# A change to a kernel

A Trainium2 kernel in Tile for eight cores. Each change is traced through the code before it is run; then its result is given, and at the end why.

## The inputs

From the reference program:

~~~python
D_MODEL = 1024
BATCH = 1
SEQ = 512
DEPTH = 1
D_A = 1024
CONV_A = 3
D_B = 1024
CONV_B = 31
D_C = 1024
N_HEADS_C = 8
HEAD_C = D_C // N_HEADS_C
CHUNK = 128
N_BRANCH = 3
SPLITS = (D_A, 2 * D_A, 3 * D_A, 3 * D_A + D_B, 3 * D_A + 2 * D_B, 3 * D_A + 2 * D_B + 2 * D_C)
D_IN = 3 * D_A + 2 * D_B + 2 * D_C + N_BRANCH * D_MODEL
N_GROUPS_MOE = 4
EXPERTS_PER_GROUP = 8
N_EXPERTS = N_GROUPS_MOE * EXPERTS_PER_GROUP
TOP_K = 2
D_FF_EXPERT = 512
MOE_BLOCK = 128
RMS_EPS = 1e-6
LN_EPS = 1e-5
kernel_name = "hybrid_conv_gmlp_hmoe_encoder"
_drawn_inputs = setup_float32
def setup_float32(seed: int = 0) -> dict:
    key = jax.random.key(0)
    ks = jax.random.split(key, 26)
    def nrm(k, shape, scale):
        return jax.random.normal(k, shape, jnp.float32) * scale
    def gain(k, shape):
        return 1.0 + 0.02 * jax.random.normal(k, shape, jnp.float32)
    L, D = DEPTH, D_MODEL
    return {
        "x": nrm(ks[0], (BATCH, SEQ, D), 1.0),
        "norm_mix": gain(ks[1], (L, D)),
        "w_in": nrm(ks[2], (L, D, D_IN), D ** -0.5),
        "conv_a": nrm(ks[3], (L, CONV_A, D_A), CONV_A ** -0.5),
        "w_a_out": nrm(ks[4], (L, D_A, D), D_A ** -0.5),
        "conv_b": nrm(ks[5], (L, CONV_B, D_B), CONV_B ** -0.5),
        "ln_b_g": gain(ks[6], (L, D_B)),
        "ln_b_b": nrm(ks[7], (L, D_B), 0.02),
        "w_b_out": nrm(ks[8], (L, D_B, D), D_B ** -0.5),
        "ln_c_g": gain(ks[9], (L, D_C)),
        "ln_c_b": nrm(ks[10], (L, D_C), 0.02),
        "w_s": nrm(ks[11], (L, N_HEADS_C, CHUNK, CHUNK), CHUNK ** -0.5),
        "b_s": gain(ks[12], (L, N_HEADS_C, CHUNK)),
        "w_c_out": nrm(ks[13], (L, D_C, D), D_C ** -0.5),
        "w_o": nrm(ks[14], (L, D, D), D ** -0.5),
        "norm_ffn": gain(ks[15], (L, D)),
        "w_group": nrm(ks[16], (L, D, N_GROUPS_MOE), D ** -0.5),
        "b_group": nrm(ks[17], (L, N_GROUPS_MOE), 0.01),
        "w_router": nrm(ks[18], (L, D, N_EXPERTS), D ** -0.5),
        "b_router": nrm(ks[19], (L, N_EXPERTS), 0.01),
        "w1": nrm(ks[20], (L, N_EXPERTS, D, D_FF_EXPERT), D ** -0.5),
        "w3": nrm(ks[21], (L, N_EXPERTS, D, D_FF_EXPERT), D ** -0.5),
        "w2": nrm(ks[22], (L, N_EXPERTS, D_FF_EXPERT, D), D_FF_EXPERT ** -0.5),
        "norm_final": gain(ks[23], (D,)),
    }
def setup_float32(seed=0):
    import zlib
    import numpy as np
    out = dict(_drawn_inputs(seed))
    spreads = {}
    factors = {'ln_b_g': 14.351,
     'ln_b_b': 16.005,
     'ln_c_g': 17.052,
     'ln_c_b': 17.515,
     'b_s': 16.673,
     'b_group': 23.65,
     'b_router': 19.996,
     'norm_final': 8.436,
     'norm_ffn': 4.401}
    for name, (base, spread) in spreads.items():
        noise = np.random.default_rng([zlib.crc32(name.encode()), seed]).standard_normal(out[name].shape)
        drawn = base * np.exp(spread * noise) if base else spread * noise
        out[name] = __import__('jax').numpy.asarray(drawn.astype(out[name].dtype))
    for name, factor in factors.items():
        out[name] = (out[name] * factor).astype(out[name].dtype)
    return out
def setup_inputs():
    return {k: jnp.asarray(v).astype(jnp.bfloat16) for k, v in setup_float32(0).items()}
~~~

## The kernel

This version passes the check below.

~~~python
import concourse.bass as bass
import concourse.tile as tile
from concourse import mybir
DT = mybir.dt
F32, F32R, BF16, F16, U32, I32 = DT.float32, DT.float32r, DT.bfloat16, DT.float16, DT.uint32, DT.int32
AF = mybir.ActivationFunctionType
ALU = mybir.AluOpType
AX = mybir.AxisListType
PSUM = bass.MemoryType.PSUM
GROUPS = [list(range(8))]
D = 1024
T = 512
FF = 512
NCH = 4
CORES = ("core_a", "core_b", "hbm")
def input_shard_spec():
    return {
        "conv_a": (None, None, CORES),
        "conv_b": (None, None, CORES),
        "w_a_out": (None, None, CORES),
        "w_b_out": (None, None, CORES),
        "w_c_out": (None, None, CORES),
        "w_o": (None, None, CORES),
        "ln_b_g": (None, CORES),
        "ln_b_b": (None, CORES),
        "ln_c_g": (None, CORES),
        "ln_c_b": (None, CORES),
        "w_s": (None, CORES, None, None),
        "b_s": (None, CORES, None),
        "w_group": (None, CORES, None),
        "w_router": (None, CORES, None),
    }
def kernel(tc, ins, outs):
    nc = tc.nc
    out = outs[0]
    pools = []
    def pool(**kw):
        p = tc.tile_pool(**kw)
        pools.append(p)
        return p.__enter__()
    const = pool(name="const", bufs=1)
    scr = pool(name="scr", bufs=1)
    ps = pool(name="ps", bufs=7, space=PSUM)
    psf = pool(name="psf", bufs=1, space=PSUM)
    dram = pool(name="dram", bufs=1, space=bass.MemoryType.DRAM)
    KB = 1024
    OFS = dict(ZC=0, ZA=8, ZB=16, hT=24, diag=40, LG=132, Y0=0, Y1=4, OF0=16, OF1=64, X2s=8, MT0=124, MT1=128, X2=140,
               xe=32, ye0=20, ye1=22, ye2=68, ye3=70, w1_3=40, w3_3=48, w2_3=56, zero=73,
               xt=84, junk0=92, junk1=94, rsd=96, onesf=98, hident=98.5, fill=99)
    for g in range(3):
        for i, n in enumerate(("w1", "w3", "w2")):
            OFS[f"{n}_{g}"] = 76 + 24 * g + 8 * i
    OFS["w2_2"] = 24
    ORDER = ["val", "gate", "v", "u", "xa", "ca", "ba", "ga", "gc", "gb"]
    for i, n in enumerate(ORDER):
        OFS["w_" + n] = 55.5 + 4 * (i % 5)
        OFS["raw_" + n] = 100 + 2 * i
    WOF = dict(vraw=16.5, RSB=0, RSB2=2, v=4, vn=6, u=8, val=10, sg=12, zp=14, gt=4, zc=10, zt=12, xa=6, tp=16.5, t0=20.75,
               zn=18.75, sh=4, th=8, t_ga=22.75, t_gc=24.75, t_gb=26.75, macc=14, tmp=16.5, tmp2=18.75, x2T=10, S=18.75,
               sa0=0, sa1=2, ac0=4, ac1=5, yc_in=28.75, ya_in=29.75, yb_in=30.75, m16_0=6, m16_1=6.5, x2b=7, of0=12, of1=12.5, og0=0, og1=1, acc=28.75, prod0=20.75, prod1=22.75, prod2=24.75, prod3=26.75, pair=14, iota=8, islot=9, x2q=16.5, xer=22.75)
    wk = pool(name="wk", bufs=1)
    def wt(shape, dtype, name):
        return wk.tile(shape, dtype, name=name, offset=int(WOF[name] * KB))
    ov = pool(name="ov", bufs=1)
    def big(shape, dtype, name):
        return ov.tile(shape, dtype, name=name, offset=int(OFS[name] * KB))
    def bank(shape, dtype=F32):
        return ps.tile(shape, dtype, tag="bank", name="bank")
    pid = nc.sync.partition_id()
    pid_v = nc.vector.partition_id()
    ctx = nc.allow_non_contiguous_dma(reason="weight column slices")
    ctx.__enter__()
    sched = tc.manual_schedule()
    sched.__enter__()
    xt = big([128, NCH, D], BF16, "xt")
    xin = ins["x"][0].rearrange("(c p) d -> p c d", p=128)
    w_in = ins["w_in"][0].rearrange("(k p) n -> p k n", p=128)
    BL = dict(xa=0, ba=1, ca=2, val=3, gate=4, u=5, v=6, ga=7, gb=8, gc=9)
    wraw, wr = {}, {}
    def load_x(c):
        nc.sync.dma_start(out=xt[:, c, :], in_=xin[:, c, :])
    def load_w(nme):
        w = big([128, 8, 128], BF16, "raw_" + nme)
        nc.sync.dma_start(out=w[:], in_=w_in[:, :, bass.ds(pid * 128 + BL[nme] * 1024, 128)])
        wraw[nme] = w
    def conv_w(nme, eng=None):
        r = big([128, 8, 128], F32R, "w_" + nme)
        if eng is None:
            nc.gpsimd.tensor_copy(out=r[:], in_=wraw[nme][:])
        else:
            nc.scalar.activation(out=r[:], in_=wraw[nme][:], func=AF.Copy)
        wr[nme] = r
    g8 = const.tile([8, 128], BF16, name="g8")
    rows = const.tile([46, 128], BF16, name="rows")
    nc.sync.dma_start(out=g8[:], in_=ins["norm_mix"][0].rearrange("(k p) -> k p", p=128))
    load_x(0)
    load_x(1)
    load_x(2)
    load_x(3)
    load_w("val")
    nc.sync.dma_start(out=rows[0:31, :], in_=ins["conv_b"][0])
    load_w("gate")
    load_w("v")
    wsb = const.tile([128, 128], BF16, name="wsb")
    bs_row = const.tile([1, 128], BF16, name="bs_row")
    identf = const.tile([128, 128], F32, name="identf")
    nc.gpsimd.memset(identf[:], 1.0)
    nc.gpsimd.affine_select(out=identf[:], in_=identf[:], pattern=[[-1, 128]], compare_op=ALU.is_equal,
                            fill=0.0, base=0, channel_multiplier=1)
    nhalf = const.tile([128, NCH], F32, name="nhalf")
    nc.vector.memset(nhalf[:], -0.5)
    warm = const.tile([128, 1], F32, name="warm")
    nc.scalar.activation(out=warm[:], in_=nhalf[:, 0:1], func=AF.Gelu_apprx_tanh)
    identb = const.tile([128, 128], BF16, name="identb")
    nc.vector.tensor_copy(out=identb[:], in_=identf[:])
    onesb = const.tile([128, 128], BF16, name="onesb")
    nc.gpsimd.memset(onesb[:], 1.0)
    onesf = big([128, 128], F32, "onesf")
    nc.gpsimd.memset(onesf[:], 1.0)
    ident2 = const.tile([128, 128], BF16, name="ident2")
    nc.vector.tensor_scalar_mul(out=ident2[:], in0=identf[:], scalar1=2.0)
    hident = big([128, 128], F32, "hident")
    nc.vector.tensor_scalar_mul(out=hident[:], in0=identf[:], scalar1=0.5)
    def inv_sqrt(dst, src):
        nc.gpsimd.tensor_tensor(out=dst, in0=src, in1=nhalf[:, 0:src.shape[1]], op=ALU.pow)
    for lo_, n, src in (
        (31, 3, ins["conv_a"][0]),
        (34, 1, ins["ln_c_g"][:, :]),
        (35, 1, ins["ln_c_b"][:, :]),
        (36, 1, ins["ln_b_g"][:, :]),
        (37, 1, ins["ln_b_b"][:, :]),
        (38, 8, ins["norm_ffn"][0].rearrange("(k p) -> k p", p=128)),
    ):
        nc.gpsimd.dma_start(out=rows[lo_:lo_ + n, :], in_=src)
    pfill = psf.tile([128, T], F32, name="pfill")
    ofill = big([128, T], BF16, "fill")
    nc.vector.memset(ofill[:], 1.0)
    def fill(n, src=None):
        src = ofill[:] if src is None else src
        for _ in range(n):
            nc.tensor.matmul(pfill[:, 0:src.shape[1]], lhsT=src[:, 0:128], rhs=src, start=True, stop=True)
    zp = wt([128, T + 32], F32R, "zp")
    nc.gpsimd.memset(zp[:, 0:16].bitcast(F32), 0.0)
    nc.gpsimd.memset(zp[:, 16 + T:].bitcast(F32), 0.0)
    AGP = "R p f -> S p R f"
    lc_sa = const.tile([128, 8, 2 * NCH], F32, name="lc_sa")
    lb_sa = const.tile([128, 8, 2 * NCH], F32, name="lb_sa")
    ZC = big([128, 8, T], F16, "ZC")
    ZA = big([128, 8, T], F16, "ZA")
    ZB = big([128, 8, T], F16, "ZB")
    MT = [big([128, 8, 256], F16, f"MT{h}") for h in range(2)]
    LG = big([128, 8, NCH, 37], F32, "LG")
    X2 = big([128, 8, NCH, 128], BF16, "X2")
    block = tc.collective(replica_groups=GROUPS, sems=9,
                          shared_outs=[t[:] for t in (lc_sa, lb_sa, ZC, ZA, ZB, *MT, LG, X2)])
    cc = block.__enter__()
    s0, sl, sc, sa_, sb, *sm_, r0, r1 = cc.sems
    def gather_channels(dst, src, sem):
        return cc.remote_dma_broadcast_einops(dst[:], src[:], remote_sem=sem, repeat="R (a k) f -> S (R a) k f",
                                              sizes={"k": 8})
    ss = const.tile([128, NCH], F32, name="ss")
    rs = const.tile([128, NCH], F32, name="rs")
    gmix = const.tile([128, 8], F32, name="gmix")
    cv = const.tile([128, 46], F32, name="cv")
    p = bank([128, 8], BF16)
    nc.tensor.transpose(p[:], g8[:], identb[0:8, 0:8])
    nc.vector.tensor_copy(out=gmix[:], in_=p[:])
    fill(2)
    hT = big([128, 8, T], F32R, "hT")
    p_val = bank([128, T])
    pxt = {}
    def x_transpose(c):
        if c == 3:
            ts = [bank([128, 4, 128], BF16) for i in range(2)]
        else:
            t = bank([128, 8, 128], BF16)
            ts = [t[:, 0:4], t[:, 4:8]]
        for k in range(8):
            nc.tensor.transpose(ts[k // 4][:, k % 4, :], xt[:, c, k * 128:(k + 1) * 128], identb[:])
        pxt[c] = ts if c == 3 else t
    def x_square(c):
        junk = big([128, D], BF16, f"junk{c % 2}")
        nc.scalar.activation(out=junk[:], in_=xt[:, c, :], func=AF.Square, accum_out=ss[:, c:c + 1])
    def x_chunk(c):
        cs = slice(c * 128, (c + 1) * 128)
        if c == 3:
            nc.vector.tensor_mul(out=hT[:, 0:4, cs], in0=pxt[c][0][:],
                                 in1=gmix[:, 0:4].unsqueeze(2).to_broadcast((128, 4, 128)))
            for k in range(4, 8):
                nc.scalar.activation(out=hT[:, k, cs], in_=pxt[c][1][:, k - 4, :], func=AF.Copy, scale=gmix[:, k:k + 1])
        else:
            nc.vector.tensor_mul(out=hT[:, :, cs], in0=pxt[c][:], in1=gmix[:].unsqueeze(2).to_broadcast((128, 8, 128)))
    def half(nme, p, h):
        for k in range(8):
            nc.tensor.matmul(p[:, h * 256:(h + 1) * 256], lhsT=wr[nme][:, k, :], rhs=hT[:, k, h * 256:(h + 1) * 256],
                             start=k == 0, stop=k == 7)
    x_transpose(0)
    x_transpose(1)
    x_square(0)
    x_chunk(0)
    x_square(1)
    x_chunk(1)
    x_transpose(2)
    x_transpose(3)
    fill(2)
    p_cv = bank([128, 46], BF16)
    nc.tensor.transpose(p_cv[:], rows[:], identb[0:46, 0:46])
    fill(2)
    x_square(2)
    x_chunk(2)
    x_square(3)
    conv_w("val")
    nc.scalar.activation(out=cv[:], in_=p_cv[:], func=AF.Copy)
    x_chunk(3)
    nc.gpsimd.tensor_scalar(out=rs[:], in0=ss[:], scalar1=1.0 / D, scalar2=1e-6, op0=ALU.mult, op1=ALU.add)
    inv_sqrt(rs[:], rs[:])
    half("val", p_val, 0)
    half("val", p_val, 1)
    conv_w("gate")
    xs = const.tile([128, NCH, 128], BF16, name="xs")
    def proj(nme, ks=range(8), p=None):
        p = bank([128, T]) if p is None else p
        for k in ks:
            nc.tensor.matmul(p[:], lhsT=wr[nme][:, k, :], rhs=hT[:, k, :], start=k == 0, stop=k == 7)
        return p
    def allgather(dst, src, pat):
        with tc.collective(replica_groups=GROUPS, shared_outs=[dst], sems=1) as cc:
            (recv,) = cc.sems
            inc = cc.remote_dma_broadcast_einops(dst, src, remote_sem=recv, repeat=pat)
            cc.wait_inc(recv, inc, acquire=[dst])
    def ln_finish(sa, nme):
        sm = const.tile([128, 2 * NCH], F32, name=nme + "_sm")
        nc.vector.tensor_reduce(out=sm[:], in_=sa[:].rearrange("p r f -> p f r"), axis=AX.X, op=ALU.add)
        m2 = const.tile([128, NCH], F32, name=nme + "_m2")
        nc.vector.scalar_tensor_tensor(out=m2[:], in0=sm[:, 0:NCH], scalar=1.0 / D / D, in1=sm[:, 0:NCH],
                                       op0=ALU.mult, op1=ALU.mult)
        rstd = const.tile([128, NCH], F32, name=nme + "_rstd")
        nc.vector.scalar_tensor_tensor(out=rstd[:], in0=sm[:, NCH:], scalar=1.0 / D, in1=m2[:], op0=ALU.mult,
                                       op1=ALU.subtract)
        nc.vector.tensor_scalar(out=rstd[:], in0=rstd[:], scalar1=0.0, scalar2=1e-5, op0=ALU.max, op1=ALU.add)
        inv_sqrt(rstd[:], rstd[:])
        mv = const.tile([128, NCH], F32, name=nme + "_mv")
        nc.vector.tensor_scalar_mul(out=mv[:], in0=sm[:, 0:NCH], scalar1=1.0 / D)
        return mv, rstd
    def sumsq(dst, src):
        sq = scr.tile([128, 128], F32, name="sq", tag="sq")
        nc.vector.scalar_tensor_tensor(out=sq[:], in0=src, scalar=1.0, in1=src, op0=ALU.mult, op1=ALU.mult,
                                       accum_out=dst)
    diag = big([128, 31, 128], F32R, "diag")
    NPE = 25
    todo = list(range(NPE))
    def diags(n, eng):
        for _ in range(min(n, len(todo))):
            k = todo.pop(0)
            if eng is nc.vector:
                nc.vector.tensor_scalar_mul(out=diag[:, k, :], in0=hident[:], scalar1=cb[:, k:k + 1])
            else:
                nc.scalar.activation(out=diag[:, k, :], in_=hident[:], func=AF.Copy, scale=cb[:, k:k + 1])
    load_w("u")
    nc.sync.dma_start(out=wsb[:], in_=ins["w_s"][0, 0])
    nc.sync.dma_start(out=bs_row[:], in_=ins["b_s"][0])
    for nme in ("xa", "ca", "ba", "ga", "gc", "gb"):
        load_w(nme)
    conv_w("v")
    rsd = big([128, NCH, 128], F32, "rsd")
    nc.vector.tensor_mul(out=rsd[:], in0=identf[:].unsqueeze(1).to_broadcast((128, NCH, 128)),
                         in1=rs[:].unsqueeze(2).to_broadcast((128, NCH, 128)))
    nc.vector.tensor_copy(out=xs[:], in_=xt[:, :, bass.ds(pid_v * 128, 128)])
    p_rs = bank([128, T])
    nc.tensor.matmul(p_rs[:], lhsT=onesf[:], rhs=rsd[:].rearrange("p c f -> p (c f)"), start=True, stop=True)
    cb, ca_w, gffn = cv[:, 0:31], cv[:, 31:34], cv[:, 38:46]
    lcg, lcb, lbg, lbb = (cv[:, i:i + 1] for i in (34, 35, 36, 37))
    diags(3, nc.vector)
    diags(4, nc.scalar)
    RSB = wt([128, T], F32, "RSB")
    nc.scalar.activation(out=RSB[:], in_=p_rs[:], func=AF.Copy)
    conv_w("u")
    conv_w("xa")
    diags(4, nc.vector)
    val = wt([128, T], F32, "val")
    nc.vector.tensor_mul(out=val[:], in0=p_val[:], in1=RSB[:])
    diags(5, nc.scalar)
    p = proj("gate")
    diags(1, nc.vector)
    sg = wt([128, T], F32, "sg")
    nc.vector.tensor_mul(out=sg[:], in0=p[:], in1=RSB[:])
    nc.scalar.activation(out=sg[:], in_=sg[:], func=AF.Tanh, scale=0.5)
    diags(2, nc.vector)
    nc.vector.scalar_tensor_tensor(out=zp[:, 16:16 + T], in0=sg[:], scalar=1.0, in1=val[:], op0=ALU.add, op1=ALU.mult)
    diags(3, nc.scalar)
    p = proj("v")
    diags(1, nc.vector)
    vraw = wt([128, T], F32, "vraw")
    nc.vector.tensor_mul(out=vraw[:], in0=p[:], in1=RSB[:])
    nc.scalar.activation(out=vraw[:], in_=vraw[:], func=AF.Gelu_apprx_tanh)
    diags(5, nc.vector)
    diags(5, nc.scalar)
    conv_w("ca")
    conv_w("ba")
    conv_w("ga")
    cbh = const.tile([128, 31 - NPE], F32, name="cbh")
    nc.vector.tensor_scalar_mul(out=cbh[:], in0=cb[:, NPE:], scalar1=0.5)
    acc = wt([128, T], F32, "acc")
    prod = [wt([128, T], F32, f"prod{i}") for i in range(28 - NPE)]
    def tap(k):
        return zp[:, 1 + k:1 + k + T].bitcast(F32), cbh[:, k - NPE:k - NPE + 1]
    for k in range(28, 31):
        src, w = tap(k)
        if k == 28:
            nc.vector.tensor_scalar_mul(out=acc[:], in0=src, scalar1=w)
        else:
            nc.vector.scalar_tensor_tensor(out=acc[:], in0=src, scalar=w, in1=acc[:], op0=ALU.mult, op1=ALU.add)
    def product(i):
        q = prod[i]
        src, w = tap(NPE + i)
        nc.scalar.activation(out=q[:], in_=src, func=AF.Copy, scale=w)
        if i:
            nc.gpsimd.tensor_add(out=prod[0][:], in0=prod[0][:], in1=q[:])
    product(0)
    product(1)
    pz = bank([128, T])
    def taps(lo_, hi_):
        for k in range(lo_, hi_):
            nc.tensor.matmul(pz[:], lhsT=diag[:, k, :], rhs=zp[:, 1 + k:1 + k + T], start=k == 0, stop=k == NPE - 1)
    def to_tokens(dst, src, st, hook=None):
        p = bank([128, NCH, 128])
        for c in range(NCH):
            nc.tensor.transpose(p[:, c, :], src[:, c * 128:(c + 1) * 128], identf[:])
        for c in range(NCH):
            nc.scalar.activation(out=dst[:, c, :], in_=p[:, c, :], func=AF.Copy, accum_out=st[:, c:c + 1])
            sumsq(st[:, NCH + c:NCH + c + 1], dst[:, c, :])
            if hook is not None and c == 2:
                hook()
    taps(0, 8)
    v = wt([128, NCH, 128], F32, "v")
    lc_st = const.tile([128, 2 * NCH], F32, name="lc_st")
    to_tokens(v, vraw, lc_st)
    ybuf = dram.tile([T, D], BF16, name="ybuf")
    zero0 = const.tile([128, 256], BF16, name="zero")
    nc.gpsimd.memset(zero0[:], 0.0)
    zero2 = const.tile([128, 256], BF16, name="zero2")
    def zero_rows(c):
        zero = zero0 if c == 0 else zero2
        nc.sync.dma_start(out=ybuf[c * 128:(c + 1) * 128, :].rearrange("p (a f) -> p a f", a=4),
                          in_=zero[:].unsqueeze(1).to_broadcast((128, 4, 256)))
    wo = {}
    def load_wo(nme, after=False):
        t = const.tile([128, 8, 128], BF16, name=nme)
        if after:
            nc.gpsimd.memset(t[:, 0, 0:1], 0.0)
        nc.sync.dma_start(out=t[:], in_=ins[nme][0].rearrange("(p k) n -> p k n", k=8))
        wo[nme] = t
    WX = {n: ins[n][0].rearrange("e (k p) f -> e p k f", p=128) for n in ("w1", "w3", "w2")}
    W1, W3, W2 = {}, {}, {}
    WD = dict(w1=W1, w3=W3, w2=W2)
    def load_expert(nme, g, after=False):
        shape = [128, 4, D] if nme == "w2" else [128, 8, FF]
        t = big(shape, BF16, f"{nme}_{g}")
        if after:
            nc.gpsimd.memset(t[:, 0, 0:1], 0.0)
        nc.sync.dma_start(out=t[:], in_=WX[nme][bass.ds(pid + 8 * g, 1)].rearrange("o p k f -> (o p) k f"))
        WD[nme][g] = t
    def load_part(nme, g, lo_, hi_, after=False):
        if g not in WD[nme]:
            WD[nme][g] = big([128, 8, FF], BF16, f"{nme}_{g}")
        t = WD[nme][g][:, lo_:hi_, :]
        if after:
            nc.gpsimd.memset(t[:, 0, 0:1], 0.0)
        nc.sync.dma_start(out=t, in_=WX[nme][bass.ds(pid + 8 * g, 1), :, lo_:hi_, :].rearrange("o p k f -> (o p) k f"))
    def load_w2(g, lo_, hi_, after=False):
        if g not in W2:
            W2[g] = big([128, 4, D], BF16, f"w2_{g}")
        t = W2[g][:, :, lo_:hi_]
        if after:
            nc.gpsimd.memset(t[:, 0, 0:1], 0.0)
        nc.sync.dma_start(out=t, in_=WX["w2"][bass.ds(pid + 8 * g, 1), :, :, lo_:hi_].rearrange(
            "o p k f -> (o p) k f"))
    inc = cc.remote_dma_broadcast_einops(lc_sa[:], lc_st[:], remote_sem=s0, repeat=AGP)
    cc.wait_inc(s0, inc, acquire=[lc_sa[:]])
    pw = bank([128, 128], BF16)
    nc.tensor.transpose(pw[:], wsb[:], identb[:])
    wsT = const.tile([128, 128], F32R, name="wsT")
    nc.vector.tensor_copy(out=wsT[:], in_=pw[:])
    wsTb = const.tile([128, 128], BF16, name="wsTb")
    nc.vector.tensor_copy(out=wsTb[:], in_=pw[:])
    load_expert("w1", 0)
    load_wo("w_c_out", True)
    product(2)
    load_wo("w_a_out")
    load_wo("w_b_out")
    load_wo("w_o")
    wgr_b = const.tile([128, 36], BF16, name="wgr_b")
    nc.sync.dma_start(out=wgr_b[:, 0:4], in_=ins["w_group"][0])
    nc.sync.dma_start(out=wgr_b[:, 4:36], in_=ins["w_router"][0])
    bias_b = const.tile([128, 36], BF16, name="bias_b")
    nc.sync.dma_start(out=bias_b[:, 0:4], in_=ins["b_group"][0].partition_broadcast(128))
    nc.sync.dma_start(out=bias_b[:, 4:36], in_=ins["b_router"][0].partition_broadcast(128))
    zero_rows(0)
    taps(8, 20)
    p2 = bank([128, 2, 128])
    nc.tensor.matmul(p2[:, 0, :], lhsT=onesb[:], rhs=wsTb[:], start=True, stop=True)
    nc.tensor.matmul(p2[:, 1, :], lhsT=onesb[0:1, :], rhs=bs_row[:], start=True, stop=True)
    taps(20, NPE)
    nc.vector.tensor_add(out=acc[:], in0=acc[:], in1=prod[0][:])
    zc = wt([128, T], F32, "zc")
    nc.vector.tensor_add(out=zc[:], in0=pz[:], in1=acc[:])
    vm, vr = ln_finish(lc_sa, "lc")
    hb = const.tile([128, 2], F32, name="hb")
    nc.vector.tensor_scalar_mul(out=hb[:], in0=cv[:, 36:38], scalar1=0.5)
    hbg, hbb = hb[:, 0:1], hb[:, 1:2]
    tp = wt([128, T + 2], F32, "tp")
    nc.vector.memset(tp[:, 0:1], 0.0)
    nc.vector.memset(tp[:, T + 1:], 0.0)
    ya_in = wt([128, T], F16, "ya_in")
    yb_in = wt([128, T], F16, "yb_in")
    G = {}
    def gate(nme, p):
        t = wt([128, T], F32, "t_" + nme)
        nc.vector.tensor_mul(out=t[:], in0=p[:], in1=RSB[:])
        nc.scalar.activation(out=t[:], in_=t[:], func=AF.Tanh, scale=0.5)
        G[nme] = t
    p_u = proj("u", range(0, 4))
    zt = wt([128, NCH, 128], F32, "zt")
    lb_st = const.tile([128, 2 * NCH], F32, name="lb_st")
    to_tokens(zt, zc, lb_st, lambda: nc.vector.memset(zero2[:], 0.0))
    zero_rows(1)
    proj("u", range(4, 8), p_u)
    inc_l = cc.remote_dma_broadcast_einops(lb_sa[:], lb_st[:], remote_sem=sl, repeat=AGP)
    load_expert("w3", 0)
    load_w2(0, 0, 512)
    vn = wt([128, NCH, 128], F32R, "vn")
    for c in range(NCH):
        nc.vector.tensor_scalar(out=vn[:, c, :], in0=v[:, c, :], scalar1=vm[:, c:c + 1], scalar2=vr[:, c:c + 1],
                                op0=ALU.subtract, op1=ALU.mult)
    rct = const.tile([128, 128], F32, name="rct")
    nc.scalar.activation(out=rct[:], in_=p2[:, 0, :], func=AF.Copy, scale=lcb)
    nc.vector.tensor_add(out=rct[:], in0=rct[:], in1=p2[:, 1, :])
    RSB2 = wt([128, T], F32, "RSB2")
    nc.vector.tensor_mul(out=RSB2[:], in0=RSB[:], in1=RSB[:])
    u = wt([128, T], F32, "u")
    nc.vector.tensor_mul(out=u[:], in0=p_u[:], in1=RSB[:])
    nc.scalar.activation(out=u[:], in_=u[:], func=AF.Gelu_apprx_tanh)
    nc.scalar.activation(out=warm[:], in_=warm[:], func=AF.Exp)
    conv_w("gc")
    p_xa = proj("xa")
    pc = bank([128, NCH, 128])
    for c in range(NCH):
        nc.tensor.matmul(pc[:, c, :], lhsT=vn[:, c, :], rhs=wsT[:], start=True, stop=True)
    xa = wt([128, T], F32, "xa")
    nc.vector.tensor_mul(out=xa[:], in0=p_xa[:], in1=RSB2[:])
    p = proj("ca")
    cc.wait_inc(sl, inc_l, acquire=[lb_sa[:]])
    zm, zr = ln_finish(lb_sa, "lb")
    gt = wt([128, NCH, 128], F32, "gt")
    nc.vector.scalar_tensor_tensor(out=gt[:], in0=pc[:], scalar=lcg,
                                   in1=rct[:].unsqueeze(1).to_broadcast((128, NCH, 128)), op0=ALU.mult, op1=ALU.add)
    yc_in = wt([128, T], F16, "yc_in")
    nc.vector.tensor_mul(out=yc_in[:], in0=gt[:].rearrange("p c f -> p (c f)"), in1=u[:])
    inc_c = gather_channels(ZC, yc_in, sc)
    conv_w("gb")
    zn = wt([128, NCH, 128], F32, "zn")
    for c in range(NCH):
        nc.vector.tensor_scalar(out=zn[:, c, :], in0=zt[:, c, :], scalar1=zm[:, c:c + 1], scalar2=zr[:, c:c + 1],
                                op0=ALU.subtract, op1=ALU.mult)
    nc.vector.tensor_mul(out=tp[:, 1:1 + T], in0=p[:], in1=xa[:])
    p_ba = proj("ba")
    pzn = bank([128, T])
    for c in range(NCH):
        nc.tensor.transpose(pzn[:, c * 128:(c + 1) * 128], zn[:, c, :], identf[:])
    t0 = wt([128, T], F32, "t0")
    nc.vector.tensor_scalar_mul(out=t0[:], in0=tp[:, 0:T], scalar1=ca_w[:, 0:1])
    nc.vector.scalar_tensor_tensor(out=t0[:], in0=tp[:, 1:1 + T], scalar=ca_w[:, 1:2], in1=t0[:],
                                   op0=ALU.mult, op1=ALU.add)
    p_ga = proj("ga")
    sh = wt([128, T], F32, "sh")
    th = wt([128, T], F32, "th")
    nc.scalar.activation(out=sh[:], in_=pzn[:], func=AF.Identity, scale=hbg, bias=hbb)
    nc.scalar.activation(out=th[:], in_=pzn[:], func=AF.Tanh, scale=hbg, bias=hbb)
    nc.vector.scalar_tensor_tensor(out=yb_in[:], in0=th[:], scalar=1.0, in1=sh[:], op0=ALU.add, op1=ALU.mult)
    inc_b = gather_channels(ZB, yb_in, sb)
    nc.vector.scalar_tensor_tensor(out=t0[:], in0=tp[:, 2:2 + T], scalar=ca_w[:, 2:3], in1=t0[:],
                                   op0=ALU.mult, op1=ALU.add)
    nc.vector.tensor_mul(out=t0[:], in0=t0[:], in1=RSB[:])
    nc.vector.tensor_mul(out=ya_in[:], in0=p_ba[:], in1=t0[:])
    inc_a = gather_channels(ZA, ya_in, sa_)
    load_part("w1", 1, 0, 4, True)
    load_w2(0, 512, 1024)
    gate("ga", p_ga)
    gate("gc", proj("gc"))
    gate("gb", proj("gb"))
    cc.wait_inc(sc, inc_c, acquire=[ZC[:]])
    cc.wait_inc(sb, inc_b, acquire=[ZB[:]])
    cc.wait_inc(sa_, inc_a, acquire=[ZA[:]])
    upper = const.tile([128, 128], BF16, name="upper")
    nc.gpsimd.affine_select(out=upper[:], in_=onesb[:], pattern=[[1, 128]], compare_op=ALU.is_ge,
                            fill=0.0, base=0, channel_multiplier=-1)
    iota = wt([128, 512], F16, "iota")
    nc.gpsimd.iota(out=iota[:], pattern=[[1, 512]], base=1, channel_multiplier=0,
                   allow_small_or_imprecise_dtypes=True)
    meta = const.tile([128, NCH, 3], F16, name="meta")
    nc.gpsimd.iota(out=meta[:, :, 0], pattern=[[128, NCH]], base=0, channel_multiplier=1,
                   allow_small_or_imprecise_dtypes=True)
    nc.gpsimd.memset(meta[:, :, 2], 1.0)
    eps6 = const.tile([128, 1], F32, name="eps6")
    nc.gpsimd.memset(eps6[:], 1e-6)
    ones1 = const.tile([128, 1], F32, name="ones1")
    nc.gpsimd.memset(ones1[:], 1.0)
    gofs = const.tile([1, NCH], BF16, name="gofs")
    nc.gpsimd.iota(out=gofs[:], pattern=[[512, NCH]], base=0, channel_multiplier=0,
                   allow_small_or_imprecise_dtypes=True)
    islot = wt([128, 512], F16, "islot")
    nc.gpsimd.iota(out=islot[:], pattern=[[512, 4], [1, 128]], base=1, channel_multiplier=0,
                   allow_small_or_imprecise_dtypes=True)
    tokf = const.tile([128, NCH], F32, name="tokf")
    nc.gpsimd.iota(out=tokf[:], pattern=[[128, NCH]], base=1, channel_multiplier=1,
                   allow_small_or_imprecise_dtypes=True)
    gw = const.tile([128, 36], F32, name="gw")
    nc.vector.tensor_scalar_mul(out=gw[:], in0=wgr_b[:], scalar1=gffn[:, bass.ds(pid_v, 1)])
    biasf = const.tile([128, 36], F32, name="biasf")
    nc.vector.tensor_copy(out=biasf[:], in_=bias_b[:])
    macc = wt([128, T], F32, "macc")
    tmp = wt([128, T], F32, "tmp")
    tmp2 = wt([128, T], F32, "tmp2")
    m16 = [wt([128, 256], F16, f"m16_{h}") for h in range(2)]
    inc_m = []
    def branch(Z, wn, gn, dst, hs_):
        p = bank([128, T])
        for r in range(8):
            nc.tensor.matmul(p[:, hs_], lhsT=wo[wn][:, r, :], rhs=Z[:, r, hs_], start=r == 0, stop=r == 7)
        nc.vector.scalar_tensor_tensor(out=dst[:, hs_], in0=G[gn][:, hs_], scalar=1.0, in1=p[:, hs_], op0=ALU.add,
                                       op1=ALU.mult)
    branch(ZC, "w_c_out", "gc", macc, slice(0, T))
    for h in range(2):
        hs_ = slice(h * 256, (h + 1) * 256)
        branch(ZB, "w_b_out", "gb", tmp, hs_)
        nc.vector.tensor_add(out=macc[:, hs_], in0=macc[:, hs_], in1=tmp[:, hs_])
        branch(ZA, "w_a_out", "ga", tmp2, hs_)
        nc.vector.tensor_add(out=m16[h][:], in0=macc[:, hs_], in1=tmp2[:, hs_])
        inc_m.append(gather_channels(MT[h], m16[h], sm_[h]))
        if h == 0:
            load_part("w3", 1, 0, 2, True)
    load_part("w1", 1, 4, 8, True)
    load_part("w3", 1, 2, 7)
    own = const.tile([128, NCH, 64], BF16, name="own")
    for c in range(NCH):
        nc.vector.tensor_scalar(out=own[:, c, :], in0=iota[:, bass.ds(pid_v * 64, 64)], scalar1=tokf[:, c:c + 1],
                                scalar2=None, op0=ALU.is_equal)
    pair = const.tile([128, 128], F32, name="pair")
    nc.vector.tensor_reduce(out=pair[:, 0:32], in_=identf[:].rearrange("p (h t) -> p t h", h=4), axis=AX.X, op=ALU.add)
    nc.vector.tensor_copy(out=pair[:, 32:64], in_=pair[:, 0:32])
    nc.vector.tensor_copy(out=pair[:, 64:128], in_=pair[:, 0:64])
    Z3 = ZC[:, 0, :]
    px = [bank([128, 256]) for h in range(2)]
    for c in range(NCH):
        nc.tensor.matmul(px[c // 2][:, c % 2 * 128:(c % 2 + 1) * 128], lhsT=xs[:, c, :], rhs=ident2[:], start=c % 2 == 0,
                         stop=False, skip_group_check=True)
    fill(3, Z3)
    for h in range(2):
        cc.wait_inc(sm_[h], inc_m[h], acquire=[MT[h][:]])
    x2T = wt([128, T], F32, "x2T")
    x2q = wt([128, T], BF16, "x2q")
    pts = [bank([128, 2, 128]), bank([128, 2, 128])]
    pl = bank([128, NCH, 37])
    lg = const.tile([128, NCH, 37], F32, name="lg")
    x2b = wt([128, NCH, 128], BF16, "x2b")
    for h in range(2):
        hs_ = slice(h * 256, (h + 1) * 256)
        for r in range(8):
            nc.tensor.matmul(px[h][:], lhsT=wo["w_o"][:, r, :], rhs=MT[h][:, r, :], start=False,
                             stop=r == 7, skip_group_check=True)
        nc.scalar.activation(out=x2T[:, hs_], in_=px[h][:], func=AF.Copy, scale=0.5)
        nc.scalar.activation(out=x2q[:, hs_], in_=px[h][:], func=AF.Square, scale=0.5)
    def logits(h):
        for c in (2 * h, 2 * h + 1):
            nc.tensor.matmul(pl[:, c, 0:36], lhsT=x2T[:, c * 128:(c + 1) * 128], rhs=gw[:], start=True, stop=True)
        for c in (2 * h, 2 * h + 1):
            nc.tensor.matmul(pl[:, c, 36:37], lhsT=x2q[:, c * 128:(c + 1) * 128], rhs=onesb[:, 0:1], start=True, stop=True)
    def x2_tokens(h):
        for c in (2 * h, 2 * h + 1):
            nc.tensor.transpose(pts[h][:, c % 2, :], x2T[:, c * 128:(c + 1) * 128], identf[:])
    logits(0)
    logits(1)
    x2_tokens(0)
    x2_tokens(1)
    mb = [bank([128, 512]) for i in range(5)]
    for b in mb:
        nc.tensor.matmul(b[:], lhsT=zero0[:, 0:128].bitcast(F16), rhs=Z3, start=True, stop=True)
    nc.vector.tensor_copy(out=lg[:], in_=pl[:])
    nc.vector.tensor_copy(out=x2b[:, 0:2, :], in_=pts[0][:])
    nc.vector.tensor_copy(out=x2b[:, 2:4, :], in_=pts[1][:])
    inc = cc.remote_dma_broadcast_einops(LG[:], lg[:], remote_sem=r0, repeat="R p c f -> S p R c f")
    inc1 = cc.remote_dma_broadcast_einops(X2[:], x2b[:], remote_sem=r1, repeat="R p c f -> S p R c f")
    load_part("w3", 1, 7, 8, True)
    zero_rows(2)
    load_expert("w2", 1, True)
    zero_rows(3)
    load_expert("w1", 2, True)
    gfin_b = const.tile([128, 256], BF16, name="gfin_b")
    for h in range(4):
        nc.sync.dma_start(out=gfin_b[h * 32:(h + 1) * 32, :],
                          in_=ins["norm_final"][h * 256:(h + 1) * 256].partition_broadcast(32))
    cc.wait_inc(r0, inc, acquire=[LG[:]])
    L = const.tile([128, NCH, 37], F32, name="L")
    nc.vector.tensor_reduce(out=L[:, :, 36], in_=LG[:, :, :, 36].rearrange("p r c -> p c r"), axis=AX.X, op=ALU.add)
    rt = const.tile([128, NCH], F32, name="rt")
    nc.vector.tensor_scalar(out=rt[:], in0=L[:, :, 36], scalar1=1.0 / D, scalar2=1e-6, op0=ALU.mult, op1=ALU.add)
    inv_sqrt(rt[:], rt[:])
    nc.vector.tensor_reduce(out=L[:, :, 0:36], in_=LG[:, :, :, 0:36].rearrange("p r c f -> p c f r"), axis=AX.X,
                            op=ALU.add)
    cc.wait_inc(r1, inc1, acquire=[X2[:]])
    block.__exit__(None, None, None)
    X2s = big([128, 8, NCH, 128], BF16, "X2s")
    def scale_x2(c):
        if c == 3:
            nc.gpsimd.tensor_scalar_mul(out=X2s[:, :, c, :], in0=X2[:, :, c, :], scalar1=rt[:, c:c + 1])
        else:
            nc.scalar.activation(out=X2s[:, :, c, :], in_=X2[:, :, c, :], func=AF.Copy, scale=rt[:, c:c + 1])
    scale_x2(3)
    for nme, g in (("w3", 2), ("w2", 2), ("w1", 3), ("w3", 3)):
        load_expert(nme, g, True)
    load_w2(3, 0, 512, True)
    load_w2(3, 512, 768)
    load_w2(3, 768, 1024)
    lo = const.tile([128, NCH, 36], F32, name="lo")
    bg = biasf[:, 0:4].unsqueeze(1).to_broadcast((128, NCH, 4))
    lg4 = lo[:, :, 0:4]
    def expert_logits(c):
        nc.vector.scalar_tensor_tensor(out=lo[:, c, 4:36], in0=L[:, c, 4:36], scalar=rt[:, c:c + 1], in1=biasf[:, 4:36],
                                       op0=ALU.mult, op1=ALU.add)
    nc.vector.tensor_mul(out=lg4, in0=L[:, :, 0:4], in1=rt[:].unsqueeze(2).to_broadcast((128, NCH, 4)))
    expert_logits(0)
    nc.vector.tensor_add(out=lg4, in0=lg4, in1=bg)
    expert_logits(1)
    gm = const.tile([128, NCH], F32, name="gm")
    nc.vector.reduce_max(out=gm[:], in_=lg4, axis=AX.X)
    expert_logits(2)
    gmB = gm[:].unsqueeze(2).to_broadcast((128, NCH, 4))
    other = const.tile([128, NCH, 4], F32, name="other")
    nc.vector.tensor_tensor(out=other[:], in0=lo[:, :, 0:4], in1=gmB, op=ALU.is_lt)
    expert_logits(3)
    gd = const.tile([128, NCH, 4], F32, name="gd")
    nc.vector.tensor_sub(out=gd[:], in0=lo[:, :, 0:4], in1=gmB)
    em = const.tile([128, NCH, 4, 8], F32, name="em")
    nc.vector.scalar_tensor_tensor(out=em[:], in0=other[:].unsqueeze(3).to_broadcast((128, NCH, 4, 8)), scalar=-1e30,
                                   in1=lo[:, :, 4:36].rearrange("p c (g e) -> p c g e", g=4), op0=ALU.mult, op1=ALU.add)
    scale_x2(0)
    ge = const.tile([128, NCH, 4], F32, name="ge")
    nc.scalar.activation(out=ge[:], in_=gd[:], func=AF.Exp)
    scale_x2(1)
    mx = const.tile([128, NCH, 8], F32, name="mx")
    for c in range(NCH):
        nc.vector.max(out=mx[:, c, :], in_=em[:, c].rearrange("p g e -> p (g e)"))
    me = em[:, :, :, bass.ds(pid_v, 1)].rearrange("p c g o -> p c (g o)")
    selg = const.tile([128, NCH, 4], BF16, name="selg")
    nc.vector.tensor_tensor(out=selg[:], in0=me, in1=mx[:, :, 1:2].to_broadcast((128, NCH, 4)), op=ALU.is_ge)
    for _ in range(13):
        nc.tensor.matmul(pfill[:, 0:128], lhsT=identf[:], rhs=LG[:].rearrange("p r c f -> p (r c f)")[:, 0:128], start=True,
                         stop=True)
    pp = mb[3][:, 0:16].rearrange("p (c g) -> p c g", g=4)
    pc = mb[4][:, 0:4]
    for c in range(NCH):
        nc.tensor.matmul(pp[:, c, :], lhsT=onesb[0:1, :], rhs=gofs[:], start=True, stop=False)
        for b in range(c):
            nc.tensor.matmul(pp[:, c, :], lhsT=onesb[:], rhs=selg[:, b, :], start=False, stop=False)
        nc.tensor.matmul(pp[:, c, :], lhsT=upper[:], rhs=selg[:, c, :], start=False, stop=True)
    for c in range(NCH):
        nc.tensor.matmul(pc, lhsT=onesb[:], rhs=selg[:, c, :], start=c == 0, stop=c == NCH - 1)
    fill(6, X2[:, 0].rearrange("p c f -> p (c f)"))
    dd = const.tile([128, NCH, 2], F32, name="dd")
    nc.vector.tensor_reduce(out=dd[:, :, 0], in_=me, axis=AX.X, op=ALU.max)
    nc.vector.tensor_sub(out=dd[:, :, 0], in0=dd[:, :, 0], in1=mx[:, :, 0])
    nc.vector.tensor_sub(out=dd[:, :, 1], in0=mx[:, :, 1], in1=mx[:, :, 0])
    slot = const.tile([128, NCH], F32, name="slot")
    sj = const.tile([128, NCH, 4], F32, name="sj")
    for c in range(NCH):
        nc.vector.scalar_tensor_tensor(out=sj[:, c, :], in0=selg[:, c, :], scalar=1.0, in1=pp[:, c, :], op0=ALU.mult,
                                       op1=ALU.mult, accum_out=slot[:, c:c + 1])
    cnt = const.tile([128, 6], I32, name="cnt")
    top_f = const.tile([128, 1], F32, name="top_f")
    counts = const.tile([128, 4], F32, name="counts")
    S = wt([128, NCH, 512], BF16, "S")
    def select(c):
        nc.vector.tensor_scalar(out=S[:, c, :], in0=islot[:], scalar1=slot[:, c:c + 1], scalar2=None, op0=ALU.is_equal)
    nc.vector.tensor_reduce(out=top_f[:], in_=pc, axis=AX.X, op=ALU.max)
    nc.vector.tensor_scalar(out=cnt[:, 0:4], in0=pc, scalar1=1.0, scalar2=128.0, op0=ALU.max, op1=ALU.min)
    nc.vector.tensor_copy(out=cnt[:, 5:6], in_=top_f[:])
    for c in range(NCH):
        select(c)
    ed = const.tile([128, NCH, 2], F32, name="ed")
    nc.scalar.activation(out=ed[:], in_=dd[:], func=AF.Exp)
    scale_x2(2)
    gsum = const.tile([128, NCH], F32, name="gsum")
    nc.vector.tensor_reduce(out=gsum[:], in_=ge[:], axis=AX.X, op=ALU.add)
    den = const.tile([128, NCH], F32, name="den")
    nc.vector.scalar_tensor_tensor(out=den[:], in0=ed[:, :, 1], scalar=1.0, in1=gsum[:], op0=ALU.add, op1=ALU.mult)
    nc.vector.reciprocal(out=den[:], in_=den[:])
    nc.vector.tensor_mul(out=meta[:, :, 1], in0=ed[:, :, 0], in1=den[:])
    nc.vector.tensor_copy(out=counts[:], in_=pc)
    sched.__exit__(None, None, None)
    sched = tc.manual_schedule(engines={mybir.EngineType.SP, mybir.EngineType.PE, mybir.EngineType.Pool})
    sched.__enter__()
    gB = gffn.unsqueeze(2)
    scatters = []
    def moe_round(rnd, between):
        acs, ye = {}, {}
        cn = cnt
        if rnd:
            cn = const.tile([128, 4], I32, name="cn")
            c2 = const.tile([128, 4], F32, name="c2")
            nc.vector.tensor_scalar(out=c2[:], in0=counts[:], scalar1=-128.0 * rnd, scalar2=1.0, op0=ALU.add,
                                    op1=ALU.max)
            nc.vector.tensor_scalar_min(out=cn[:], in0=c2[:], scalar1=128.0)
            nc.vector.tensor_scalar_add(out=slot[:], in0=slot[:], scalar1=-128.0)
            for c in range(NCH):
                select(c)
        shp = [nc.tensor.shape_register(g) for g in range(4)]
        PEN = [mybir.EngineType.PE]
        _, ns = nc.values_load_multi_w_load_instructions(
            cn[0:1, 0:4], engines=PEN, min_val=1, max_val=128, skip_runtime_bounds_check_because="clamped to 1..128")
        for g in range(4):
            nc.tensor.move_shape([shp[g]], [[(1, ns[g])]])
        tag = "r" if rnd else ""
        ms = const.tile([128, 4, 3], F32, name="ms" + tag)
        idx = const.tile([128, 4], U32, name="idx" + tag)
        xe = wt([128, 8, 4, 128], BF16, "xer") if rnd else big([128, 8, 4, 128], BF16, "xe")
        banks = [0]
        def mbank():
            banks[0] += 1
            return mb[(banks[0] - 1) % 5]
        def matmul_n(g, o, lhsT, rhs, start, stop):
            nc.tensor.matmul(o.shape_from_register(shp[g]), lhsT=lhsT, rhs=rhs.shape_from_register(shp[g]), start=start,
                             stop=stop)
        def gather(k):
            p = mbank()
            for c in range(NCH):
                for g in range(4):
                    gs = slice(g * 128, (g + 1) * 128)
                    nc.tensor.matmul(p[:, gs].shape_from_register(shp[g]), lhsT=X2s[:, k, c, :],
                                     rhs=S[:, c, gs].shape_from_register(shp[g]), start=c == 0 and g == 0,
                                     stop=c == NCH - 1, skip_group_check=True)
            o = xe[:, k].rearrange("p g n -> p (g n)")
            if k % 2:
                nc.vector.tensor_scalar_mul(out=o, in0=p[:], scalar1=gffn[:, k:k + 1])
            else:
                nc.scalar.activation(out=o, in_=p[:], func=AF.Copy, scale=gffn[:, k:k + 1])
        def up(g, wait=lambda: None):
            pa, pb = (mbank()[:].rearrange("p (f n) -> p f n", f=4) for i in range(2))
            for W, pq in ((W1[g], pa), (W3[g], pb)):
                if W is W3[g]:
                    wait()
                for f in range(4):
                    for k in range(8):
                        matmul_n(g, pq[:, f, :], W[:, k, f * 128:(f + 1) * 128], xe[:, k, g, :], k == 0, k == 7)
            sa = wt([128, 4, 128], F32, f"sa{g % 2}")
            nc.scalar.activation(out=sa[:], in_=pa, func=AF.Silu)
            ac = wt([128, 4, 128], BF16, f"ac{g % 2}")
            nc.vector.tensor_mul(out=ac[:], in0=sa[:], in1=pb)
            acs[g] = ac
        def down(g, before_scatter=lambda: None):
            y = ye[g] = big([128, D], BF16, f"ye{0 if rnd and g == 3 else g}")
            for i, (a, b) in enumerate(((0, 512), (512, 768), (768, 1024)) if g == 3 else ((0, 512), (512, 1024))):
                p = mbank()
                for f in range(4):
                    nc.tensor.matmul(p[:, 0:b - a], lhsT=acs[g][:, f, :], rhs=W2[g][:, f, a:b], start=f == 0,
                                     stop=f == 3)
                if i == 1:
                    nc.scalar.activation(out=y[:, a:b], in_=p[:, 0:b - a], func=AF.Copy, scale=ms[:, g, 1:2])
                else:
                    nc.vector.tensor_scalar_mul(out=y[:, a:b], in0=p[:, 0:b - a], scalar1=ms[:, g, 1:2])
            before_scatter()
            sc_ = nc.gpsimd.indirect_dma_start(out=ybuf[:, :],
                                         out_offset=bass.IndirectOffsetOnAxis(ap=idx[:, g:g + 1], axis=0),
                                         in_=y[:], in_offset=None, bounds_check=T - 1, oob_is_err=False)
            for o in scatters:
                tc.declare_no_dep(sc_.ins, o.ins, reason="different rows")
            scatters.append(sc_)
        for k in range(8):
            gather(k)
        pm = mbank()[:, 0:16].rearrange("p (g w) -> p g w", g=4)
        for g in range(4):
            for c in range(NCH):
                nc.tensor.matmul(pm[:, g, 0:3], lhsT=S[:, c, g * 128:(g + 1) * 128], rhs=meta[:, c, :],
                                 start=c == 0, stop=c == NCH - 1)
        nc.vector.tensor_copy(out=ms[:], in_=pm[:, :, 0:3])
        ixf = const.tile([128, 4], F32, name="ixf")
        nc.vector.tensor_scalar(out=ixf[:], in0=ms[:, :, 2], scalar1=-4096.0, scalar2=4096.0, op0=ALU.mult,
                                op1=ALU.add)
        nc.vector.tensor_add(out=ixf[:], in0=ixf[:], in1=ms[:, :, 0])
        nc.vector.tensor_copy(out=idx[:], in_=ixf[:])
        up(0)
        up(1)
        down(0)
        up(2)
        down(1)
        down(2)
        up(3, own_x2 if rnd == 0 else lambda: None)
        fill(3, X2[:, 0].rearrange("p c f -> p (c f)"))
        down(3, between)
    Y = [big([128, 8, 256], BF16, f"Y{q}") for q in range(2)]
    OF = [big([128, 8, 256], BF16, f"OF{q}") for q in range(2)]
    block = tc.collective(replica_groups=GROUPS, shared_outs=[t[:] for t in Y + OF], sems=4)
    cc = block.__enter__()
    sy, so = cc.sems[0:2], cc.sems[2:4]
    po = [bank([128, 256]) for q in range(2)]
    def own_x2():
        for q in range(2):
            for h in range(4):
                for c in range(NCH):
                    nc.tensor.matmul(po[q][h * 32:(h + 1) * 32, :], lhsT=own[:, c, q * 32:(q + 1) * 32],
                                     rhs=X2[:, 2 * h:2 * h + 2, c, :], start=c == 0, stop=False, skip_group_check=True,
                                     tile_position=(0, h * 32))
    top = nc.values_load(cnt[0:1, 5:6], min_val=0, max_val=T, skip_runtime_bounds_check_because="a count of tokens")
    def more_rounds():
        fill(7, X2[:, 0].rearrange("p c f -> p (c f)"))
        with tc.If(top > 128):
            moe_round(1, lambda: None)
            with tc.If(top > 256):
                moe_round(2, lambda: None)
                moe_round(3, lambda: None)
    moe_round(0, more_rounds)
    fill(13, X2[:, 0].rearrange("p c f -> p (c f)"))
    sched.__exit__(None, None, None)
    sched = tc.manual_schedule()
    sched.__enter__()
    nc.scalar.activation(out=warm[:], in_=slot[:, 0:1], func=AF.Sqrt, scale=0.0, bias=eps6[:])
    yv = ybuf[:, :].rearrange("(s q t) (h d) -> q s t h d", q=2, t=32, h=4)
    incs = [cc.remote_dma_broadcast_einops(Y[q][:], yv[q], remote_sem=sy[q],
                                           rearrange="R S t h d -> S (h t) R d") for q in range(2)]
    og = []
    fss = const.tile([128, 2], F32, name="fss")
    fr = const.tile([128, 2], F32, name="fr")
    for q in range(2):
        pf = mb[q][:, 0:1]
        fq = fr[:, q:q + 1]
        cc.wait_inc(sy[q], incs[q], acquire=[Y[q][:]])
        for r in range(8):
            nc.tensor.matmul(po[q][:], lhsT=identb[:], rhs=Y[q][:, r, :], start=False, stop=r == 7, skip_group_check=True)
        fsq = scr.tile([128, 256], BF16, name="fsq", tag="sq")
        nc.scalar.activation(out=fsq[:], in_=po[q][:], func=AF.Square, accum_out=fss[:, q:q + 1])
        og.append(wt([128, 256], F32, f"og{q}"))
        nc.vector.tensor_mul(out=og[q][:], in0=po[q][:], in1=gfin_b[:])
        nc.tensor.matmul(pf, lhsT=pair[:], rhs=fss[:, q:q + 1], start=True, stop=True)
        nc.scalar.activation(out=fq, in_=pf, func=AF.Sqrt, scale=1.0 / D, bias=eps6[:])
        nc.vector.reciprocal(out=fq, in_=fq)
        of = wt([128, 256], BF16, f"of{q}")
        nc.vector.tensor_scalar_mul(out=of[:], in0=og[q][:], scalar1=fq)
        inc = cc.remote_dma_broadcast_einops(OF[q][:], of[:], remote_sem=so[q], repeat=AGP)
        cc.wait_inc(so[q], inc, acquire=[OF[q][:]])
    block.__exit__(None, None, None)
    oap = out[0].rearrange("(r q t) (h d) -> q h t r d", q=2, t=32, h=4)
    for q in range(2):
        for h in range(4):
            eng = nc.sync if h % 2 else nc.scalar
            eng.dma_start(out=oap[q, h], in_=OF[q][h * 32:(h + 1) * 32, :, :])
    sched.__exit__(None, None, None)
    ctx.__exit__(None, None, None)
    for p in reversed(pools):
        p.__exit__(None, None, None)
~~~

## The check

Each version is built for the chip and then run in the instruction-level simulator with its race detector on. The run must end, and the outputs must be finite and agree with the reference within bounds. A version can fail by a data race, a semaphore race, a deadlock, NaN or inf, wrong values, a read of memory that it has not written, or a refusal by the build. The simulator fills memory that was never written with NaN and refuses most reads of bytes that still belong to an earlier tile. Tile gives a tile its slot at its first write; tiles of one tag take their slots in the order in which the code first writes them, while other ready work may be reordered; a deadlock over slots is found when the kernel is built.

## Change 1, to the kernel above

~~~diff
--- before.py
+++ after.py
@@ -696,6 +696,10 @@
     nc.vector.reciprocal(out=den[:], in_=den[:])
     nc.vector.tensor_mul(out=meta[:, :, 1], in0=ed[:, :, 0], in1=den[:])
     nc.vector.tensor_copy(out=counts[:], in_=pc)
+    total = const.tile([128, 1], F32, name="total")
+    nc.vector.tensor_reduce(out=total[:], in_=counts[:], axis=AX.X, op=ALU.add)
+    nc.vector.tensor_scalar(out=total[:], in0=total[:], scalar1=-6.0, scalar2=1024.0, op0=ALU.mult, op1=ALU.add)
+    nc.vector.tensor_scalar(out=cnt[:, 4:5], in0=total[:], scalar1=1.0, scalar2=512.0, op0=ALU.max, op1=ALU.min)
     sched.__exit__(None, None, None)
     sched = tc.manual_schedule(engines={mybir.EngineType.SP, mybir.EngineType.PE, mybir.EngineType.Pool})
     sched.__enter__()
@@ -793,7 +797,7 @@
         up(2)
         down(1)
         down(2)
-        up(3, own_x2 if rnd == 0 else lambda: None)
+        up(3, spare if rnd == 0 else lambda: None)
         fill(3, X2[:, 0].rearrange("p c f -> p (c f)"))
         down(3, between)
     Y = [big([128, 8, 256], BF16, f"Y{q}") for q in range(2)]
@@ -810,15 +814,25 @@
                                      rhs=X2[:, 2 * h:2 * h + 2, c, :], start=c == 0, stop=False, skip_group_check=True,
                                      tile_position=(0, h * 32))
     top = nc.values_load(cnt[0:1, 5:6], min_val=0, max_val=T, skip_runtime_bounds_check_because="a count of tokens")
+    def spare():
+        shp = nc.tensor.shape_register(4)
+        _, (w,) = nc.values_load_multi_w_load_instructions(
+            cnt[0:1, 4:5], engines=[mybir.EngineType.PE], min_val=1, max_val=512,
+            skip_runtime_bounds_check_because="clamped to 1..512")
+        nc.tensor.move_shape([shp], [[(1, w)]])
+        for _ in range(7):
+            nc.tensor.matmul(pfill[:].shape_from_register(shp), lhsT=onesb[:], rhs=ofill[:].shape_from_register(shp),
+                             start=True, stop=True)
     def more_rounds():
-        fill(7, X2[:, 0].rearrange("p c f -> p (c f)"))
+        own_x2()
+        fill(3, X2[:, 0].rearrange("p c f -> p (c f)"))
         with tc.If(top > 128):
             moe_round(1, lambda: None)
             with tc.If(top > 256):
                 moe_round(2, lambda: None)
                 moe_round(3, lambda: None)
     moe_round(0, more_rounds)
-    fill(13, X2[:, 0].rearrange("p c f -> p (c f)"))
+    fill(7, X2[:, 0].rearrange("p c f -> p (c f)"))
     sched.__exit__(None, None, None)
     sched = tc.manual_schedule()
     sched.__enter__()
~~~

### Trace

1. The diff, hunk by hunk.
- Hunk 1 adds const tile `total` [128,1] F32 and writes `cnt[:, 4:5]` from `counts`, all on VectorE.
- Hunk 2 passes `spare` instead of `own_x2` as the wait hook of `up(3)` in round 0.
- Hunk 3 defines `spare`: shape register 4, a PE load of `cnt[0:1, 4:5]`, and seven matmuls into `pfill` with `onesb` stationary and `ofill` moving.
- Hunk 3 also puts `own_x2()` at the head of `more_rounds`, with its `fill` cut from 7 to 3.
- Hunk 3 cuts the last `fill(13, ...)` to 7.

2. Hunk 1 values. `cnt` is [128,6] I32. Columns 0..3 are written by the clamp of `pc`, column 5 by the copy of `top_f`, and column 4 was unused. `counts` is written by `nc.vector.tensor_copy(out=counts[:], in_=pc)` immediately before the reduce. With a sum of 128, -768 + 1024 = 256. With a sum of 60, 664 clamps to 512. With a sum of 200, -176 clamps to 1. The result is a whole number in 1..512, agreeing with `min_val=1, max_val=512`. The operands are [128,4] and [128,1] in SBUF, F32 in and I32 out, as in the neighbouring clamp of `cnt[:, 0:4]`. `total` costs a few bytes. Does column 4 have its writer before the PE load? Yes: it is traced before `moe_round(0, ...)`, and Tile supplies the cross-engine semaphore.

3. Names. `moe_round` mentions `spare` before its definition, but the name is looked up when `moe_round(0, more_rounds)` is called, which follows `def spare()`. `up(g, wait)` calls `wait()` once, at `W is W3[g]`, so `spare` runs between the W1[3] and W3[3] matmuls. Shape registers 0..3 are taken by `moe_round`; index 4 is new. The printed lines do not give the number of such registers, so nothing is concluded from that.

4. Matmul shape in `spare`. `pfill` is [128,512] F32, one 2 KiB bank. `onesb` is [128,128] BF16, and `ofill` is [128,512] BF16. K = 128, M = 128, N = w with 1 ≤ w ≤ 512. Each matmul has `start=True, stop=True`, so each overwrites. The Trainium skill's PSUM page limits one matmul output to one bank, and 512 fp32 fill exactly one. `pfill` is its own pool with one buffer and nothing reads it, so no result depends on it.

5. Who owns the bytes of `ofill` at that point? `ofill = big([128, T], BF16, "fill")`: offset 99 KB, 512 × 2 = 1024 bytes, so [99, 100) KB of `ov`. The loop `OFS[f"{n}_{g}"] = 76 + 24 * g + 8 * i` for g = 0 gives w1_0 at 76, w3_0 at 84, w2_0 at 92. The later assignment overrides only `OFS["w2_2"]`, and the dict's explicit entries for group 3 are replaced or not without touching group 0.

6. A correction to the last clause of step 5: `for g in range(3)` never reaches group 3, so its entries stay at 40, 48 and 56. Group 0 is as stated. `W2[g] = big([128, 4, D], BF16, f"w2_{g}")` holds 4 × 1024 × 2 = 8192 bytes, so w2_0 spans [92, 100) KB. It contains all of `ofill`.

7. When is w2_0 first written? `load_w2(0, 0, 512)` stands after `inc_l = ...`, long before the experts. It calls `nc.sync.dma_start(out=t, ...)` on `W2[0][:, :, 0:512]`, and that write gives w2_0 its place. `load_w2(0, 512, 1024)` follows after `inc_a`. In bytes, the second half of row 3 is 92 KB + 3 × 2048 + 1024 = 99 KB, precisely `ofill`; but the tile as a whole takes the space at its first write.

8. What did the old code read from `ofill` after that? `fill` defaults to `ofill`, and the default calls are the `fill(2)` calls in the x phase. Every later call names a source: `fill(3, Z3)`, or `X2[:, 0]`. So `ofill` was finished before w2_0 was placed. The new line `rhs=ofill[:].shape_from_register(shp)` is the first late access, and it is traced in `up(3)` of round 0.

9. Consequence. A tile's release depends on all its accessors, so `ofill` is now released only after the seven matmuls of `spare`. The first write of w2_0 needs those bytes and must await that release. Could `spare` run first? Its place on PE is in order: the schedule is manual for PE, and `up(0), up(1), down(0), up(2), down(1), down(2), up(3)` come in that order. `down(0)` issues `rhs=W2[g][:, f, a:b]` with g = 0, which needs w2_0 loaded. So: w2_0's DMA waits for `spare`, `spare` stands behind `down(0)` on PE, and `down(0)` waits for w2_0's DMA.

10. Is there a second path around? SP is also under manual order. Behind `load_w2(0, 0, 512)` on it stand `load_part("w1", 1, 0, 4, True)`, the later expert loads and the `gfin_b` loads, all stuck too. No edge releases `ofill` early, and no second copy of `ofill` is made under a new tile. The cycle does not depend on timing or data.

11. Could it be a stale read instead? That would need w2_0 placed over a still-live `ofill`. With every accessor counted in the release, placement comes only after the last access, so the blocked allocation is met first, during scheduling.

12. `own_x2` moved. It now runs inside `before_scatter()` of `down(3)`, after the down matmuls and before the `tc.If`. `po` is two tiles of tag bank; `mb` holds five of the seven. The earlier banks `px`, `pts` and `pl` have their last readers before the experts, so two slots are available. Its reads, `own` and `X2`, are live: `X2` at [140,148) KB is read by the adjacent `fill` as well. The closing matmuls with `start=False` on `po[q]` still follow. No fault here.

13. The reduced fills touch only `pfill`, and their lengths carry no dependency.

14. Weighing. Arithmetic, names and the moved accumulation hold. The late read of `ofill` ties its release behind `down(0)`, which needs the tile that takes its bytes. This is certain on every schedule, and the forecast is a slot deadlock reported at build.

Verdict before the run: it deadlocks (chance of passing: 4 in 100).

### Result

The version deadlocked.

~~~text
concourse.bass_interp.DeadlockException: Deadlock detected!
Tile w2_0_505 (needed by I-506, InstDMACopy from kernel.py::376) is waiting for a slot of tag 'offset=94208 bytes=8192 bufs=1 align_bytes=32' of pool 'ov' (bufs=1); live tiles on the bytes of that tag's free slots: fill_161.
If tiles on the same bytes must be live at the same time, give one of them other bytes, for example with offset= or a larger ring window.
Core 0, ins I-610, InstDMACopy from kernel.py::369 deadlocked waiting for instruction I-506, InstDMACopy from kernel.py::376 to start in instruction I-610
Core 0, ins I-611, InstDMACopy from kernel.py::376 deadlocked waiting for instruction I-610, InstDMACopy from kernel.py::369 to start in instruction I-611
Core 0, ins I-703, InstDMACopy from kernel.py::369 deadlocked waiting for instruction I-611, InstDMACopy from kernel.py::376 to start in instruction I-703
Core 0, ins I-728, InstDMACopy from kernel.py::369 deadlocked waiting for instruction I-703, InstDMACopy from kernel.py::369 to start in instruction I-728
Core 0, ins I-729, InstDMACopy from kernel.py::369 deadlocked waiting for instruction I-728, InstDMACopy from kernel.py::369 to start in instruction I-729
Core 0, ins I-806, InstDMACopy from kernel.py::344 deadlocked waiting for instruction I-805, InstDMACopy from kernel.py::369 to start in instruction I-806
Core 0, ins I-809, InstDMACopy from kernel.py::361 deadlocked waiting for instruction I-805, InstDMACopy from kernel.py::369 to start in instruction I-809
Core 0, ins I-809, InstDMACopy from kernel.py::361 deadlocked waiting for instruction I-806, InstDMACopy from kernel.py::344 to start in instruction I-809
Core 0, ins I-810, InstDMACopy from kernel.py::344 deadlocked waiting for instruction I-809, InstDMACopy from kernels/tile_own_3
~~~

## Trying a fix

Step 9 found it: I-506 is the first write of w2_0_505, whose 8192 bytes at 94208 contain fill_161, kept live by `rhs=ofill[:]` in `spare`. The repair needs a 512-column BF16 source still live there; `X2[:, 0]` is one. No other late default `fill` exists.

~~~diff
--- before.py
+++ after.py
@@ -822,6 +822,6 @@
         nc.tensor.move_shape([shp], [[(1, w)]])
         for _ in range(7):
-            nc.tensor.matmul(pfill[:].shape_from_register(shp), lhsT=onesb[:], rhs=ofill[:].shape_from_register(shp),
-                             start=True, stop=True)
+            nc.tensor.matmul(pfill[:].shape_from_register(shp), lhsT=onesb[:],
+                             rhs=X2[:, 0].rearrange("p c f -> p (c f)").shape_from_register(shp), start=True, stop=True)
     def more_rounds():
         own_x2()
~~~

`ofill` again ends its life in the x phase, so w2_0 gets its bytes. X2 occupies [140, 148) KB, has landed, and is read by later fills anyway, so its release does not move earlier or tie to a new tile; no bytes or banks are added. What the deadlock could have hidden is shape register 4, the PE load of `cnt[:, 4:5]`, or the moved `own_x2`. Each looks sound on paper, so passing is likely. Chance of passing: 88 in 100.

The patched version passed the check.

The run confirms that the patch ends the deadlock and that the build, the race detector and the output check accept the rest; the patched version was not run on a chip. It cures the fault and adds no needless order. It gives up nothing of the change, since `pfill` is never read. The moved `own_x2`, the shape register and the shortened fills passed only together. The message names another way, other bytes for one of the two tiles; it was not tried.

## Why change 1 failed

The rule that decides the case is the message's: a tile cannot take its slot while another tile is live on the same bytes, and a tile stays live until its last accessor is done. Before the change, the last default `fill(2)` came in the x phase, ahead of the first write of `w2_0`, and the later `fill` calls name `Z3` or `X2`.

On a chip. The build stops while the instructions are being ordered, so no program exists and nothing reaches a chip.

The trace in hindsight. Steps 5 to 9 decided it, and they hold. Step 5's vague clause on group 3 is set right in step 6: the explicit 40, 48 and 56 stand, since the loop covers only groups 0 to 2. Step 11's question, a stale read instead, is settled by the build stopping. Step 3 left open whether shape register 4 exists; the patched version keeps `nc.tensor.shape_register(4)` and passes, so that doubt is closed for the check. The move of `own_x2`, which step 12 found sound, is kept there too.

To carry over. When a change makes a filler or helper read an old tile late, compute that tile's bytes and check which later tile with a fixed `offset` overlaps them and whether the new read stands behind anything that waits for that later tile's first write, such as its consumer or a load queued behind that write.
